# A change to a kernel

A Trainium2 kernel in Tile. Each change is traced through the code before it is run; then its result is given, and at the end why.

## The inputs

From the reference program:

~~~python
D_MODEL = 1024
BATCH = 1
SEQ = 512
DEPTH = 1
HEAD_DIM = 64
RWKV_HEADS = 8
ATTN_HEADS = 8
RWKV_WIDTH = RWKV_HEADS * HEAD_DIM
ATTN_WIDTH = ATTN_HEADS * HEAD_DIM
D_MIX = RWKV_WIDTH + ATTN_WIDTH
DECAY_RANK = 64
ICLR_RANK = 64
MOBA_BLOCK = 256
MOBA_TOPK = 3
Q_CHUNK = 32
RMS_EPS = 1e-6
GN_EPS = 64e-5
NEG = -1e30
N_RWKV_COLS = 3 * RWKV_WIDTH + DECAY_RANK + ICLR_RANK
N_ATTN_COLS = 3 * ATTN_WIDTH
D_IN_PROJ = N_RWKV_COLS + N_ATTN_COLS + D_MIX
RWKV_SPLITS = (RWKV_WIDTH, 2 * RWKV_WIDTH, 3 * RWKV_WIDTH, 3 * RWKV_WIDTH + DECAY_RANK)
kernel_name = "hymba_rwkv7_moba_alibi_sandwich"
_drawn_inputs = setup_inputs
def setup_inputs(seed: int = 0) -> dict:
    key = jax.random.key(seed)
    ks = jax.random.split(key, 16)
    L, D = DEPTH, D_MODEL
    nrm = jax.random.normal
    return {
        "x": nrm(ks[0], (BATCH, SEQ, D), jnp.float32),
        "g_pre": 1.0 + 0.05 * nrm(ks[1], (L, D), jnp.float32),
        "w_in": nrm(ks[2], (L, D, D_IN_PROJ), jnp.float32) * D ** -0.5,
        "tshift_mu": jax.random.uniform(ks[3], (L, N_RWKV_COLS), jnp.float32),
        "w0": jax.random.uniform(ks[4], (L, RWKV_WIDTH), jnp.float32, -6.0, 1.0),
        "w2": nrm(ks[5], (L, DECAY_RANK, RWKV_WIDTH), jnp.float32) * 0.5 * DECAY_RANK ** -0.5,
        "a0": 0.1 * nrm(ks[6], (L, RWKV_WIDTH), jnp.float32),
        "a2": nrm(ks[7], (L, ICLR_RANK, RWKV_WIDTH), jnp.float32) * 0.5 * ICLR_RANK ** -0.5,
        "k_k": 0.85 + 0.05 * nrm(ks[8], (L, RWKV_WIDTH), jnp.float32),
        "k_a": 1.0 + 0.05 * nrm(ks[9], (L, RWKV_WIDTH), jnp.float32),
        "r_k": 0.1 * nrm(ks[10], (L, RWKV_HEADS, HEAD_DIM), jnp.float32),
        "lnx_w": 1.0 + 0.05 * nrm(ks[11], (L, RWKV_WIDTH), jnp.float32),
        "lnx_b": 0.02 * nrm(ks[12], (L, RWKV_WIDTH), jnp.float32),
        "w_out": nrm(ks[13], (L, D_MIX, D), jnp.float32) * D_MIX ** -0.5,
        "g_post": 1.0 + 0.05 * nrm(ks[14], (L, D), jnp.float32),
    }
def setup_inputs(seed=0):
    import zlib
    import numpy as np
    out = dict(_drawn_inputs(seed))
    spreads = {}
    factors = {'w2': 3.408, 'lnx_b': 4.393}
    for name, (base, spread) in spreads.items():
        noise = np.random.default_rng([zlib.crc32(name.encode()), seed]).standard_normal(out[name].shape)
        drawn = base * np.exp(spread * noise) if base else spread * noise
        out[name] = __import__('jax').numpy.asarray(drawn.astype(out[name].dtype))
    for name, factor in factors.items():
        out[name] = (out[name] * factor).astype(out[name].dtype)
    return out
~~~

## The kernel

This version passes the check below. Lines that stand in the diff are not repeated here, as marked.

~~~python
import math
from contextlib import ExitStack
import concourse.bass as bass
import concourse.tile as tile
from concourse import mybir
from concourse.masks import make_identity
from concourse._compat import with_exitstack
F32 = mybir.dt.float32
F32R = mybir.dt.float32r
AF = mybir.ActivationFunctionType
ALU = mybir.AluOpType
AX = mybir.AxisListType
PSUM = bass.MemoryType.PSUM
DRAM = bass.MemoryType.DRAM
# ... lines 15 to 23 stand in the diff
GN_EPS = 64e-5
NEG = -1e30
HALF_DECAY = 0.5 * math.exp(-0.5)
MU, W0, A0, KK, KA, LNW, LNB, RK, GP = 0, 13, 17, 21, 25, 29, 33, 37, 41
NPRM = 49
@with_exitstack
def hybrid_layer(ctx, tc, x, g_pre, w_in, tshift_mu, w0, w2, a0, a2, k_k, k_a, r_k,
                 lnx_w, lnx_b, w_out, g_post, out):
    nc = tc.nc
# ... lines 33 to 70 stand in the diff
    bones = cst.tile([128, 128], F32, name="bones")
# ... lines 72 to 87 stand in the diff
    nc.vector.memset(eps[:, 0:1], RMS_EPS)
    nc.vector.memset(eps[:, 1:2], GN_EPS)
    dist = cst.tile([128, T], F32, name="dist")
    nc.gpsimd.iota(dist, pattern=[[1, T]], base=128 - T, channel_multiplier=-1,
                   allow_small_or_imprecise_dtypes=True)
# ... lines 93 to 99 stand in the diff
    nc.vector.tensor_scalar(omm, prm[:, MU:MU + 13], -1.0, 1.0, ALU.mult, ALU.add)
    hprm = cst.tile([128, 16], F32, name="hprm")
    nc.vector.tensor_scalar(hprm[:, 0:8], prm[:, W0:W0 + 8], 0.5, None, ALU.mult)
    nc.vector.tensor_scalar(hprm[:, 8:12], prm[:, KA:KA + 4], 0.5, None, ALU.mult)
# ... lines 104 to 140 stand in the diff
            for k in range(KT):
                nc.tensor.matmul(ps, w[:, k * 128:(k + 1) * 128], h[:, k, :], start=(n == 0), stop=(n == 23))
                n += 1
        return ps
    def shifted(c0, m, name):
        ps = proj(c0)
        t = t2(name)
# ... lines 148 to 160 stand in the diff
        thw = t2("thw")
        nc.scalar.activation(thw, ps, AF.Tanh, scale=0.5, bias=hprm[:, p:p + 1])
        ps = mps("ps_za")
        nc.tensor.matmul(ps, lora[64:128, 128 * p:128 * p + 128], wa[64:128, :], start=True, stop=True)
        tha = t2("tha")
# ... lines 166 to 390 stand in the diff
                nc.scalar.activation(PT[:, 0:n], ps[:, 0:n], AF.Copy)
            ps = mps("ps_o")
# ... lines 393 to 485 stand in the diff
def kernel(**inputs):
    import numpy as _np
    import concourse.bacc as _bacc
    import concourse.tile as _tile
    from concourse import mybir as _mybir
    from concourse.bass_utils import run_bass_kernel_spmd as _run
    nc = _bacc.Bacc("TRN2", target_bir_lowering=False, num_devices=1)
    arrays, args = {}, []
    for name in _INS:
        a = _np.ascontiguousarray(inputs[name])
        arrays[f"in_{name}_dram"] = a
        args.append(nc.dram_tensor(f"in_{name}_dram", a.shape, _mybir.dt.from_np(a.dtype), kind="ExternalInput").ap())
    for i, (shape, dtype) in enumerate(_OUTS):
        dt = _mybir.dt.from_np(_np.dtype(dtype))
        args.append(nc.dram_tensor(f"out_{i}_dram", shape, dt, kind="ExternalOutput").ap())
    with _tile.TileContext(nc) as tc:
        hybrid_layer(tc, *args)
    r = _run(nc, [arrays], core_ids=[0])
    got = tuple(r.results[0][f"out_{i}_dram"] for i in range(len(_OUTS)))
    return got[0]
~~~

## The check

Each version is built for the chip and then run in the instruction-level simulator with its race detector on. The run must end, and the outputs must be finite and agree with the reference within bounds. A version can fail by a data race, a semaphore race, a deadlock, NaN or inf, wrong values, a read of memory that it has not written, or a refusal by the build. The simulator fills memory that was never written with NaN and refuses most reads of bytes that still belong to an earlier tile. Tile gives a tile its slot at its first write; tiles of one tag take their slots in the order in which the code first writes them, while other ready work may be reordered; a deadlock over slots is found when the kernel is built.

## Change 1, to the kernel above

~~~diff
--- before.py
+++ after.py
@@ -15,9 +15,10 @@
 T = 512
 D = 1024
 HD = 64
-C = 32
+C = 64
 NCH = T // C
 NP = 4
+NH = 8
 KT = D // 128
 NB = T // 128
 RMS_EPS = 1e-6
@@ -33,38 +34,38 @@
     cst = ctx.enter_context(tc.tile_pool(name="cst", bufs=1))
     big = ctx.enter_context(tc.tile_pool(name="big", bufs=1))
     wp = ctx.enter_context(tc.tile_pool(name="wp", bufs=2))
-    tp = ctx.enter_context(tc.tile_pool(name="tp", bufs=12))
+    tp = ctx.enter_context(tc.tile_pool(name="tp", bufs=6))
     sm = ctx.enter_context(tc.tile_pool(name="sm", bufs=2))
-    dr = ctx.enter_context(tc.tile_pool(name="dr", bufs=2, space=DRAM))
+    dr = ctx.enter_context(tc.tile_pool(name="dr", bufs=1, space=DRAM))
     pp = ctx.enter_context(tc.tile_pool(name="pp", bufs=2, space=PSUM))
     pm = ctx.enter_context(tc.tile_pool(name="pm", bufs=3, space=PSUM))
     pc = ctx.enter_context(tc.tile_pool(name="pc", bufs=3, space=PSUM))
-    slots = {n: big.tile([128, 2048], F32, tag=n, name=n) for n in
-             ("AR0", "AR1", "Am0", "Am1", "BT0", "BT1", "BK", "UV", "V", "aq", "ak", "ya")}
+    names = ["Am0", "Am1", "Am2", "Am3", "AR0", "AR1", "BT0", "BT1", "UV0", "UV1", "BK", "BQ", "V", "qk"]
+    slots = {n: big.tile([128, 2048], F32, tag=n, name=n) for n in names}
     def slot(name, *dims):
         letters = "abcd"[:len(dims)]
         kw = dict(zip(letters, dims))
         return slots[name].rearrange(f"p ({' '.join(letters)}) -> p {' '.join(letters)}", **kw)
-    def t2(name, shape=(128, T), tag="t", bufs=7):
-        return tp.tile(list(shape), F32, tag=tag, name=name, bufs=bufs)
-    def mps(name, shape=(128, 512)):
-        return pm.tile(list(shape), F32, tag="m", name=name)
-    def cps(name, shape):
+    def reslot(name, *dims):
+        return big.tile([128, *dims], F32R, tag=name, name="r_" + name)
+    def t2(name, *dims):
+        return tp.tile([128, *(dims or (T,))], F32, tag="t", name=name)
+    def mps(name):
+        return pm.tile([128, 512], F32, tag="m", name=name)
+    def cps(name, *shape):
         return pc.tile(list(shape), F32, tag="c", name=name)
+    def small(name, *shape, bufs=2):
+        return sm.tile(list(shape), F32, name=name, tag=name, bufs=bufs)
     xt = x[0].rearrange("(b p) d -> p b d", p=128)
-    xsb = []
+    xsb = [slot(f"Am{b}", 2, D) for b in range(NB)]
     for b in range(NB):
-        xs = wp.tile([128, D], F32, tag="wraw", name="xs", bufs=2)
-        nc.sync.dma_start(xs, xt[:, b, :])
-        xsb.append(xs)
-    rows = cst.tile([NPRM, 128], F32, name="rows")
-    for src, at, n in ((tshift_mu, MU, 13), (w0, W0, 4), (a0, A0, 4), (k_k, KK, 4), (k_a, KA, 4),
-                       (lnx_w, LNW, 4), (lnx_b, LNB, 4), (g_pre, GP, 8)):
+        nc.sync.dma_start(xsb[b][:, 0, :], xt[:, b, :])
+    rows = t2("rows", 128)
+    for src, at, n in ((g_pre, GP, 8), (tshift_mu, MU, 13), (w0, W0, 4), (a0, A0, 4), (k_k, KK, 4),
+                       (k_a, KA, 4), (lnx_w, LNW, 4), (lnx_b, LNB, 4)):
         nc.sync.dma_start(rows[at:at + n, :], src[0].rearrange("(a p) -> a p", p=128))
     nc.sync.dma_start(rows[RK:RK + 4, :], r_k[0].rearrange("(a e) j -> a (e j)", e=2))
     lora = cst.tile([128, 512], F32, name="lora")
-    nc.sync.dma_start(lora[0:64, :], w2[0])
-    nc.sync.dma_start(lora[64:128, :], a2[0])
     win = w_in[0].rearrange("(k p) c -> p k c", p=128)
     ident = cst.tile([128, 128], F32, name="ident")
     make_identity(nc, ident)
@@ -72,16 +73,14 @@
     nc.vector.memset(bones, 0.0)
     nc.vector.memset(bones[0:64, 0:64], 1.0)
     nc.vector.memset(bones[64:128, 64:128], 1.0)
-    mask = cst.tile([128, 4, 32], F32, name="mask")
-    nc.vector.memset(mask, 0.0)
-    for g in range(4):
-        for half in range(2):
-            blk = mask[32 * g:32 * g + 32, 2 * half + (g % 2), :]
-            nc.vector.memset(blk, 1.0)
-            nc.gpsimd.affine_select(out=blk, in_=blk, pattern=[[1, 32]],
-                                    compare_op=ALU.is_gt if half == 0 else ALU.is_ge,
+    mask = cst.tile([128, 2, C], F32, name="mask")
+    nc.vector.memset(mask, 1.0)
+    for g in range(2):
+        for i, op in enumerate((ALU.is_gt, ALU.is_ge)):
+            blk = mask[64 * g:64 * g + 64, i, :]
+            nc.gpsimd.affine_select(out=blk, in_=blk, pattern=[[1, C]], compare_op=op,
                                     fill=0.0, base=0, channel_multiplier=-1)
-    keep = cst.tile([128, NCH, C], F32, name="keep")
+    keep = cst.tile([128, 2 * NCH, 32], F32, name="keep")
     nc.vector.memset(keep, 1.0)
     nc.vector.memset(keep[:, :, 0:1], 0.0)
     eps = cst.tile([128, 2], F32, name="eps")
@@ -93,7 +92,7 @@
     nc.gpsimd.affine_select(out=dist, in_=dist, pattern=[[-1, T]], compare_op=ALU.is_ge,
                             fill=256.0 * NEG, base=T - 128, channel_multiplier=1)
     ps = mps("ps_prm")
-    nc.tensor.transpose(ps[:, 0:NPRM], rows, ident[0:NPRM, 0:NPRM])
+    nc.tensor.transpose(ps[:, 0:NPRM], rows[0:NPRM, :], ident[0:NPRM, 0:NPRM])
     prm = cst.tile([128, NPRM], F32, name="prm")
     nc.vector.tensor_copy(prm, ps[:, 0:NPRM])
     omm = cst.tile([128, 13], F32, name="omm")
@@ -104,37 +103,28 @@
     nc.vector.tensor_scalar(hprm[:, 12:16], prm[:, KA:KA + 4], -0.5, 1.0, ALU.mult, ALU.add)
     def col(i):
         return prm[:, i:i + 1]
-    xhi = big.tile([128, KT, T], F32R, tag="xh", name="xhi", bufs=2)
-    xlo = big.tile([128, KT, T], F32R, tag="xh", name="xlo", bufs=2)
-    scaled = []
+    xhi = big.tile([128, KT, T], F32R, name="xhi")
+    xlo = big.tile([128, KT, T], F32R, name="xlo")
     for b in range(NB):
-        sq = slot(("AR0", "AR1")[b // 2], 2, D)[:, b % 2, :]
-        ss = sm.tile([128, 1], F32, name="ss", bufs=4)
-        nc.scalar.activation(sq, xsb[b], AF.Square, accum_out=ss)
-        rs = sm.tile([128, 1], F32, name="rs", bufs=4)
-        nc.scalar.activation(rs, ss, AF.Sqrt, scale=1.0 / D, bias=eps[:, 0:1])
-        rr = sm.tile([128, 1], F32, name="rr", bufs=4)
-        nc.vector.reciprocal(rr, rs)
-        xn = slot(("Am0", "Am1")[b // 2], 2, D)[:, b % 2, :]
-        nc.vector.tensor_scalar(xn, xsb[b], rr, None, ALU.mult)
-        scaled.append(xn)
+        ss = small("ss", 128, 1, bufs=4)
+        nc.scalar.activation(xsb[b][:, 1, :], xsb[b][:, 0, :], AF.Square, accum_out=ss)
+        nc.scalar.activation(ss, ss, AF.Sqrt, scale=1.0 / D, bias=eps[:, 0:1])
+        nc.vector.reciprocal(ss, ss)
+        nc.vector.tensor_scalar(xsb[b][:, 1, :], xsb[b][:, 0, :], ss, None, ALU.mult)
     for k in range(KT):
         ps = mps("ps_x")
         for b in range(NB):
-            nc.tensor.transpose(ps[:, b * 128:(b + 1) * 128], scaled[b][:, k * 128:(k + 1) * 128], ident)
+            nc.tensor.transpose(ps[:, b * 128:(b + 1) * 128], xsb[b][:, 1, k * 128:(k + 1) * 128], ident)
         nc.scalar.activation(xhi[:, k, :], ps, AF.Copy, scale=col(GP + k))
         nc.vector.scalar_tensor_tensor(xlo[:, k, :], ps, col(GP + k), xhi[:, k, :].bitcast(F32),
                                        ALU.mult, ALU.subtract)
-    def split_w(src):
-        raw = wp.tile([128, 1024], F32, tag="wraw", name="wraw", bufs=2)
-        nc.sync.dma_start(raw.rearrange("p (k c) -> p k c", k=src.shape[1]) if len(src.shape) == 3 else raw, src)
-        hi = wp.tile([128, 1024], F32R, tag="whi", name="whi", bufs=2)
-        lo = wp.tile([128, 1024], F32R, tag="wlo", name="wlo", bufs=2)
+    def proj(c0):
+        raw = wp.tile([128, 1024], F32, tag="wraw", name="wraw")
+        nc.sync.dma_start(raw.rearrange("p (k c) -> p k c", k=KT), win[:, :, c0:c0 + 128])
+        hi = wp.tile([128, 1024], F32R, tag="whi", name="whi")
+        lo = wp.tile([128, 1024], F32R, tag="wlo", name="wlo")
         nc.scalar.activation(hi, raw, AF.Copy)
         nc.gpsimd.tensor_sub(lo, raw, hi.bitcast(F32))
-        return hi, lo
-    def proj(c0):
-        hi, lo = split_w(win[:, :, c0:c0 + 128])
         ps = pp.tile([128, T], F32, tag="p", name="ps_proj")
         n = 0
         for w, h in ((hi, xhi), (hi, xlo), (lo, xhi)):
@@ -148,13 +138,19 @@
         nc.scalar.activation(t, ps, AF.Copy, scale=omm[:, m:m + 1])
         nc.vector.scalar_tensor_tensor(t[:, 1:T], ps[:, 0:T - 1], col(MU + m), t[:, 1:T], ALU.mult, ALU.add)
         return t
+    AR = [slot(f"AR{p // 2}", 2, NCH, 2, C)[:, p % 2] for p in range(NP)]
+    Am = [slot(f"Am{p}", 2, NCH, 2, C) for p in range(NP)]
+    BT = [slot(f"BT{p // 2}", 2, NCH, 128)[:, p % 2] for p in range(NP)]
+    UV = [slot(f"UV{c // 4}", 4, NH, HD)[:, c % 4] for c in range(NCH)]
+    dec = cst.tile([128, NP, NCH, 2], F32, name="dec")
+    nc.vector.memset(dec, 0.0)
+    for g in range(2):
+        nc.gpsimd.memset(slot(f"UV{g}", 2048)[0:64], 0.0)
+    bonus = [cst.tile([128, T], F32, name=f"bonus{p}") for p in range(NP)]
     wa = cst.tile([128, T], F32, name="wa")
-    lo_t = shifted(1536, 12, "lora_t")
-    nc.scalar.activation(wa[0:64, :], lo_t[0:64, :], AF.Tanh)
-    nc.vector.tensor_copy(wa[64:128, :], lo_t[64:128, :])
-    bonus = [None] * NP
-    yfeat = [None] * NP
-    def rwkv_prep(p, UV, q):
+    def flat(m):
+        return m.rearrange("p a b -> p (a b)")
+    def rwkv_prep(p):
         k = shifted(512 + 128 * p, 4 + p, "k")
         ps = mps("ps_zw")
         nc.tensor.matmul(ps, lora[0:64, 128 * p:128 * p + 128], wa[0:64, :], start=True, stop=True)
@@ -166,225 +162,231 @@
         nc.scalar.activation(tha, ps, AF.Tanh, scale=0.5, bias=hprm[:, 4 + p:5 + p])
         nc.vector.tensor_scalar(thw, thw, -HALF_DECAY, -HALF_DECAY, ALU.mult, ALU.add)
         L = t2("L")
-        nc.vector.tensor_tensor_scan(L, keep.rearrange("p a b -> p (a b)"), thw, 0.0, ALU.mult, ALU.add)
-        E = sm.tile([128, NCH, C + 1], F32, name="E", bufs=1)
-        nc.gpsimd.memset(E[:, :, 0:1], 1.0)
-        Lv = L.rearrange("p (a b) -> p a b", b=C)
-        nc.scalar.activation(E[:, :, 1:C + 1], Lv, AF.Exp)
+        nc.vector.tensor_tensor_scan(L, flat(keep), thw, 0.0, ALU.mult, ALU.add)
+        L4 = L.rearrange("p (c h t) -> p c h t", h=2, t=32)
+        hl = small("hl", 128, NCH, 1)
+        nc.vector.tensor_copy(hl, L4[:, :, 0, 31:32])
+        nc.vector.tensor_tensor(L4[:, :, 0, :], L4[:, :, 0, :], hl.to_broadcast([128, NCH, 32]), ALU.subtract)
+        dl = small("dl", 128, NCH, 1)
+        nc.vector.tensor_add(dl[:, 0:NCH - 1], L4[:, 0:NCH - 1, 1, 31:32], hl[:, 1:NCH])
+        for e in range(2):
+            h = slice(64 * e, 64 * e + 64)
+            nc.scalar.activation(dec[h, p, 0:NCH - 1, e], dl[h, 0:NCH - 1, 0], AF.Exp)
+        E = small("E", 128, NCH, C + 1, bufs=1)
+        nc.scalar.activation(E[:, :, 0:1], hl, AF.Exp, scale=-1.0)
+        nc.scalar.activation(E[:, :, 1:C + 1], L.rearrange("p (c t) -> p c t", t=C), AF.Exp)
         en = t2("en")
         nc.scalar.activation(en, L, AF.Exp, scale=-1.0)
-        dec = sm.tile([128, NCH], F32, name="dec", bufs=4)
-        nc.vector.tensor_copy(dec.rearrange("p (a b) -> p a b", b=1), E[:, :, C:C + 1])
         sq = t2("ksq")
         nc.scalar.activation(sq, k, AF.Square, scale=col(KK + p))
         ps = mps("ps_ss")
         for b in range(NB):
             nc.tensor.matmul(ps[:, 2 * b:2 * b + 2], sq[:, 128 * b:128 * b + 128], bones[:, 0:128:64],
                              start=True, stop=True)
-        n2 = sm.tile([128, 2 * NB], F32, name="n2", bufs=2)
+        n2 = small("n2", 128, 2 * NB)
         nc.vector.tensor_scalar(n2, ps[:, 0:2 * NB], 1e-24, None, ALU.max)
-        n1 = sm.tile([128, 2 * NB], F32, name="n1", bufs=2)
-        nc.scalar.activation(n1, n2, AF.Sqrt)
-        rn = t2("rn", (128, 2 * NB, 64))
-        nc.vector.reciprocal(n2, n1)
-        nc.vector.tensor_copy(rn, n2.unsqueeze(2).to_broadcast([128, 2 * NB, 64]))
+        nc.scalar.activation(n2, n2, AF.Sqrt)
+        nc.vector.reciprocal(n2, n2)
+        rn = t2("rn", 2 * NB, HD)
+        nc.vector.tensor_copy(rn, n2.unsqueeze(2).to_broadcast([128, 2 * NB, HD]))
         ps = mps("ps_rn")
         for b in range(NB):
-            nc.tensor.transpose(ps[:, 128 * b:128 * b + 128],
-                                rn[:, 2 * b:2 * b + 2, :].rearrange("p a b -> p (a b)"), ident)
+            nc.tensor.transpose(ps[:, 128 * b:128 * b + 128], flat(rn[:, 2 * b:2 * b + 2, :]), ident)
         kkn = t2("kkn")
         nc.vector.scalar_tensor_tensor(kkn, k, col(KK + p), ps, ALU.mult, ALU.mult)
+        v3 = lambda t: t.rearrange("p (c t) -> p c t", t=C)
+        BK = slot("BK", 2, NCH, 2, C)[:, p % 2]
+        nc.vector.scalar_tensor_tensor(AR[p][:, :, 0, :], v3(kkn), -1.0, E[:, :, 0:C], ALU.mult, ALU.mult)
+        nc.vector.tensor_mul(kkn, kkn, en)
         g = t2("g")
         nc.vector.tensor_scalar(g, tha, hprm[:, 8 + p:9 + p], hprm[:, 12 + p:13 + p], ALU.mult, ALU.add)
-        kp = t2("kp")
-        nc.vector.tensor_mul(kp, k, g)
+        nc.vector.tensor_mul(k, k, g)
         nc.vector.tensor_scalar(tha, tha, 0.5, 0.5, ALU.mult, ALU.add)
-        kb = t2("kb")
-        nc.vector.tensor_mul(kb, kkn, en)
+        nc.vector.tensor_mul(BK[:, :, 0, :], v3(kkn), v3(tha))
+        nc.vector.tensor_mul(BK[:, :, 1, :], v3(k), v3(en))
         r = shifted(128 * p, p, "r")
-        AR = slot(f"AR{q}", NCH, 4, C)
-        BK = slot("BK", NCH, 4, C)
-        v4 = lambda t: t.rearrange("p (a b) -> p a b", b=C)
-        for e in range(2):
-            h = slice(64 * e, 64 * e + 64)
-            for M in (AR, BK):
-                nc.gpsimd.memset(M[h, :, 1 - e:4:2, :], 0.0)
-            nc.vector.tensor_mul(BK[h, :, e, :], v4(kb)[h], v4(tha)[h])
-            nc.vector.tensor_mul(BK[h, :, 2 + e, :], v4(kp)[h], v4(en)[h])
-            nc.vector.scalar_tensor_tensor(AR[h, :, e, :], v4(kkn)[h], -1.0, E[h, :, 0:C], ALU.mult, ALU.mult)
-            nc.vector.tensor_mul(AR[h, :, 2 + e, :], v4(r)[h], E[h, :, 1:C + 1])
-        rk = t2("rk")
-        nc.vector.scalar_tensor_tensor(rk, r, col(RK + p), kp, ALU.mult, ALU.mult)
-        Am = slot(f"Am{q}", NCH, 4, C)
-        BT = slot(f"BT{q}", NCH, 128)
-        for c0 in range(0, NCH, 4):
-            ps = mps("ps_A")
-            for c in range(4):
-                nc.tensor.matmul(ps[:, 128 * c:128 * c + 128], BK[:, c0 + c].rearrange("p a b -> p (a b)"),
-                                 AR[:, c0 + c].rearrange("p a b -> p (a b)"), start=True, stop=True)
-            nc.vector.tensor_mul(Am[:, c0:c0 + 4].rearrange("p c a b -> p c (a b)"),
-                                 ps.rearrange("p (c n) -> p c n", c=4),
-                                 mask.rearrange("p a b -> p (a b)").unsqueeze(1).to_broadcast([128, 4, 128]))
+        nc.vector.tensor_mul(AR[p][:, :, 1, :], v3(r), E[:, :, 1:C + 1])
+        nc.vector.scalar_tensor_tensor(r, r, col(RK + p), k, ALU.mult, ALU.mult)
+        msk = flat(mask).unsqueeze(1).to_broadcast([128, 4, 128])
+        for c0 in (0, 4):
+            for e in range(2):
+                h = slice(64 * e, 64 * e + 64)
+                ps = mps("ps_A")
+                for c in range(4):
+                    nc.tensor.matmul(ps[:, 128 * c:128 * c + 128], flat(BK[h, c0 + c]), flat(AR[p][h, c0 + c]),
+                                     start=True, stop=True)
+                nc.vector.tensor_mul(Am[p][:, e, c0:c0 + 4].rearrange("p c a b -> p c (a b)"),
+                                     ps.rearrange("p (c n) -> p c n", c=4), msk)
             ps = mps("ps_BT")
             for c in range(4):
-                nc.tensor.transpose(ps[:, 128 * c:128 * c + 128],
-                                    BK[:, c0 + c].rearrange("p a b -> p (a b)"), ident)
-            nc.scalar.activation(BT[:, c0:c0 + 4, :], ps.rearrange("p (c n) -> p c n", c=4), AF.Copy)
+                nc.tensor.transpose(ps[:, 128 * c:128 * c + 128], flat(BK[:, c0 + c]), ident)
+            nc.scalar.activation(BT[p][:, c0:c0 + 4, :], ps.rearrange("p (c n) -> p c n", c=4), AF.Copy)
+        for hf in range(2):
+            d = slice(32 * hf, 32 * hf + 32)
+            nc.sync.dma_start(bd[hf, p].rearrange("n s t -> s n t"),
+                              Am[p][d, :, :, 0, d].rearrange("s e c t -> s (e c) t"))
         v = shifted(1024 + 128 * p, 8 + p, "v")
         ps = mps("ps_bon")
-        nc.tensor.matmul(ps, bones, rk, start=True, stop=True)
-        bonus[p] = cst.tile([128, T], F32, name=f"bonus{p}")
+        nc.tensor.matmul(ps, bones, r, start=True, stop=True)
         nc.vector.tensor_mul(bonus[p], ps, v)
         ps = mps("ps_vt")
         for b in range(NB):
             nc.tensor.transpose(ps[:, 128 * b:128 * b + 128], v[:, 128 * b:128 * b + 128], ident)
         pv = ps.rearrange("p (b e i) -> p b e i", b=NB, e=2)
-        for s in range(4):
-            for e in range(2):
-                dst = UV[64 + 32 * e:96 + 32 * e, s:NCH:4, q, :]
-                src = pv[32 * s:32 * s + 32, :, e, :]
-                if e:
+        for g in range(2):
+            uv = slot(f"UV{g}", 4, NH, HD)
+            for s in range(2):
+                dst = uv[64:128, s:4:2, 2 * p:2 * p + 2, :]
+                src = pv[64 * s:64 * s + 64, 2 * g:2 * g + 2]
+                if s:
                     nc.vector.tensor_copy(dst, src)
                 else:
                     nc.scalar.activation(dst, src, AF.Copy)
-        return AR, Am, BT, dec
-    def rwkv_inverse(ops):
-        bd = dr.tile([2, 2, NCH, C, C], F32, name="bd", tag="bd")
-        qd = dr.tile([2, 2, NCH, C, C], F32, name="qd", tag="qd")
-        for q in range(2):
+    bd = dr.tile([2, NP, 2 * NCH, 32, 32], F32, name="bd")
+    qd = dr.tile([2, NP, 2 * NCH, 32, 32], F32, name="qd")
+    td = dr.tile([NP, 2 * NCH, 32, 32], F32, name="td")
+    def rwkv_inverse():
+        BQ = slot("BQ", 2, 32, 32)
+        B, Q = BQ[:, 0], BQ[:, 1]
+        nc.sync.dma_start(flat(B), bd.rearrange("h p n s t -> (h p n) (s t)"))
+        tm = sm.tile([128, 240], F32, name="tm", bufs=1)
+        nc.vector.tensor_copy(Q, B)
+        nc.vector.memset(flat(Q)[:, 0:1024:33], 1.0)
+        for u in range(1, 31):
+            w = 31 - u
+            t = tm[:, 0:u * w].rearrange("n (s t) -> n s t", t=w)
+            nc.vector.tensor_mul(t, Q[:, 0:u, u:u + 1].to_broadcast([128, u, w]),
+                                 B[:, u:u + 1, u + 1:32].to_broadcast([128, u, w]))
+            nc.vector.tensor_add(Q[:, 0:u, u + 1:32], Q[:, 0:u, u + 1:32], t)
+        nc.sync.dma_start(qd.rearrange("h p n s t -> (h p n) (s t)"), flat(Q))
+        nc.vector.tensor_copy(B[0:64], Q[0:64].rearrange("n s t -> n t s"))
+        nc.sync.dma_start(td.rearrange("p n s t -> (p n) (s t)"), flat(B[0:64]))
+        QX = slot("BK", 2 * NH * NCH // 2, 32)
+        nc.sync.dma_start(QX[0:32], td.rearrange("p n s t -> s (p n) t"))
+        for p in range(NP):
+            for hf in range(2):
+                d = slice(32 * hf, 32 * hf + 32)
+                nc.sync.dma_start(Am[p][d, :, :, 0, d].rearrange("s e c t -> s (e c) t"),
+                                  qd[hf, p].rearrange("n s t -> s n t"))
+        for p in range(NP):
+            ps = mps("ps_x1")
             for e in range(2):
-                nc.sync.dma_start(bd[q, e].rearrange("c s t -> s c t"), ops[q][1][32 * e:32 * e + 32, :, e, :])
-        BQ = slot("BK", 2, C, C)
-        B, Q = BQ[0:64, 0], BQ[0:64, 1]
-        nc.sync.dma_start(B.rearrange("n s t -> n (s t)"), bd.rearrange("q e c s t -> (q e c) (s t)"))
-        tm = sm.tile([64, 256], F32, name="tm", bufs=1)
-        nc.vector.tensor_copy(Q, B)
-        nc.vector.memset(Q.rearrange("n s t -> n (s t)")[:, 0:C * C:C + 1], 1.0)
-        for u in range(1, C - 1):
-            w = C - 1 - u
-            t = tm[:, 0:u * w].rearrange("n (s t) -> n s t", t=w)
-            nc.vector.tensor_mul(t, Q[:, 0:u, u:u + 1].to_broadcast([64, u, w]),
-                                 B[:, u:u + 1, u + 1:C].to_broadcast([64, u, w]))
-            nc.vector.tensor_add(Q[:, 0:u, u + 1:C], Q[:, 0:u, u + 1:C], t)
-        nc.sync.dma_start(qd.rearrange("q e c s t -> (q e c) (s t)"), Q.rearrange("n s t -> n (s t)"))
-        for q in range(2):
+                for c in range(NCH):
+                    n = e * NCH + c
+                    nc.tensor.matmul(ps[32:64, 32 * n:32 * n + 32], Am[p][0:32, e, c, 0, 32:64],
+                                     QX[0:32, 16 * p + n, :], start=True, stop=True)
+            nc.vector.tensor_copy(QX[32:64, 16 * p:16 * p + 16, :],
+                                  ps[32:64].rearrange("s (n t) -> s n t", t=32))
+            ps = mps("ps_x2")
             for e in range(2):
-                nc.sync.dma_start(ops[q][1][32 * e:32 * e + 32, :, e, :], qd[q, e].rearrange("c s t -> s c t"))
-    def rwkv_chain(ops, UV, yt):
-        P = None
-        f = lambda m: m.rearrange("p a b -> p (a b)")
-        yp = None
+                for c in range(NCH):
+                    n = e * NCH + c
+                    nc.tensor.matmul(ps[0:32, 32 * n:32 * n + 32], QX[32:64, 16 * p + n, :],
+                                     Am[p][32:64, e, c, 0, 32:64], start=True, stop=True)
+            nc.scalar.activation(Am[p][0:32, :, :, 0, 32:64].rearrange("s e c t -> s (e c) t"),
+                                 ps[0:32].rearrange("s (n t) -> s n t", t=32), AF.Copy)
+    yt = slot("BK", NB, NH, HD)
+    def rwkv_chain():
+        P = [None, None]
         for c in range(NCH):
-            rp = cps("rp", [64, 2, HD])
-            for q in range(2):
-                AR, Am, BT, dec = ops[q]
-                nc.tensor.matmul(rp[:, q, :], f(Am[64:128, c, 0:2, :]), UV[64:128, c, q, :], start=True, stop=(P is None))
-                if P is not None:
-                    nc.tensor.matmul(rp[:, q, :], f(AR[:, c, 0:2, :]), P[:, q, :], start=False, stop=True)
-            rs = sm.tile([64, 2, HD], F32, name="rsb", bufs=2)
-            nc.scalar.activation(rs, rp, AF.Copy)
-            up = cps("up", [64, 2, HD])
-            for q in range(2):
-                nc.tensor.matmul(up[:, q, :], f(ops[q][1][0:64, c, 0:2, :]), rs[:, q, :], start=True, stop=True)
-            nc.vector.tensor_copy(UV[0:64, c, :, :], up)
-            if c < NCH - 1:
-                dp = cps("dp", [128, 2, HD])
-                Pn = sm.tile([128, 2, HD], F32, name="Pst", bufs=3)
-                for q in range(2):
-                    AR, Am, BT, dec = ops[q]
-                    nc.tensor.matmul(dp[:, q, :], BT[:, c, :], UV[:, c, q, :], start=True, stop=True)
-                    if P is None:
-                        nc.vector.tensor_scalar(Pn[:, q, :], dp[:, q, :], dec[:, c:c + 1], None, ALU.mult)
+            uv = UV[c]
+            for g in range(2):
+                hs = slice(4 * g, 4 * g + 4)
+                heads = [(h, 4 * g + h, 2 * g + h // 2, h % 2) for h in range(4)]
+                P0 = P[g]
+                rp = cps("rp", 64, 4, HD)
+                for i, h, p, e in heads:
+                    nc.tensor.matmul(rp[:, i, :], Am[p][:, e, c, 0, :], uv[:, h, :], start=(i == 0),
+                                     stop=(c == 0 and i == 3))
+                for q in range(2 if c else 0):
+                    nc.tensor.matmul(flat(rp[:, 2 * q:2 * q + 2, :]), AR[2 * g + q][:, c, 0, :], P0[:, q],
+                                     start=False, stop=(q == 1))
+                rs = small("rsb", 64, 4, HD, bufs=2)
+                nc.scalar.activation(rs, rp, AF.Copy)
+                up = cps("up", 64, 4, HD)
+                for i, h, p, e in heads:
+                    nc.tensor.matmul(up[:, i, :], Am[p][0:64, e, c, 0, :], rs[:, i, :], start=True, stop=True)
+                nc.vector.tensor_copy(uv[0:64, hs, :], up)
+                if c < NCH - 1:
+                    dp = cps("dp", 128, 2, 128)
+                    for q in range(2):
+                        nc.tensor.matmul(dp[:, q, :], BT[2 * g + q][:, c, :],
+                                         flat(uv[:, 4 * g + 2 * q:4 * g + 2 * q + 2, :]), start=True, stop=True)
+                    Pn = small(f"P{g}", 128, 2, 128, bufs=2)
+                    P4 = Pn.rearrange("p q (e i) -> p q e i", e=2)
+                    db = dec[:, 2 * g:2 * g + 2, c, :].unsqueeze(3).to_broadcast([128, 2, 2, HD])
+                    if c:
+                        nc.vector.tensor_add(Pn, dp, P0)
+                        nc.vector.tensor_mul(P4, P4, db)
                     else:
-                        Pd = sm.tile([128, HD], F32, name="Pd", bufs=2)
-                        nc.gpsimd.tensor_scalar(Pd, P[:, q, :], dec[:, c:c + 1], None, ALU.mult)
-                        nc.vector.scalar_tensor_tensor(Pn[:, q, :], dp[:, q, :], dec[:, c:c + 1], Pd,
-                                                       ALU.mult, ALU.add)
-            yp = cps("yp", [64, 2, HD])
-            o = 64 * (c % 2)
-            for q in range(2):
-                AR, Am, BT, dec = ops[q]
-                nc.tensor.matmul(yp[:, q, :], f(Am[:, c, 2:4, :]), UV[:, c, q, :], start=True, stop=(P is None))
-                if P is not None:
-                    nc.tensor.matmul(yp[:, q, :], f(AR[:, c, 2:4, :]), P[:, q, :], start=False, stop=True)
-            nc.scalar.activation(yt[o:o + 64, c // 2], yp, AF.Copy)
-            P = Pn
-            yield
-    def rwkv_norm(half, yt):
-        G = NB * 2
-        for c0 in range(0, NCH // 2, 4):
-            y = yt[:, c0:c0 + 4].rearrange("p c q i -> p (c q) i")
-            s1 = sm.tile([128, G], F32, name="s1", bufs=2)
-            nc.vector.tensor_reduce(s1, y, AX.X, ALU.add)
-            nc.vector.tensor_scalar(s1, s1, 1.0 / HD, None, ALU.mult)
-            nc.vector.tensor_sub(y, y, s1.unsqueeze(2).to_broadcast([128, G, HD]))
-            sq = t2("gsq", (128, G, HD), tag="n", bufs=1)
-            nc.scalar.activation(sq, y, AF.Square)
-            s2 = sm.tile([128, G], F32, name="s2", bufs=2)
-            nc.vector.tensor_reduce(s2, sq, AX.X, ALU.add)
-            nc.scalar.activation(s2, s2, AF.Sqrt, scale=1.0 / HD, bias=eps[:, 1:2])
-            nc.vector.reciprocal(s2, s2)
-            nc.vector.tensor_mul(y, y, s2.unsqueeze(2).to_broadcast([128, G, HD]))
-            ps = mps("ps_y")
-            for c in range(4):
-                nc.tensor.transpose(ps[:, 128 * c:128 * c + 128],
-                                    yt[:, c0 + c].rearrange("p q i -> p (q i)"), ident)
-            pv = ps.rearrange("p (c e t) -> p c e t", e=2, t=C)
-            for q in range(2):
-                p = 2 * half + q
-                yn = t2("yn", tag="n", bufs=1)
-                cs = slice(64 * c0, 64 * c0 + 256)
-                for e in range(2):
-                    h = slice(64 * e, 64 * e + 64)
-                    nc.scalar.activation(yn[h, cs].rearrange("p (c t) -> p c t", t=C),
-                                         pv[64 * q:64 * q + 64, :, e, :], AF.Identity,
-                                         scale=prm[h, LNW + p:LNW + p + 1], bias=prm[h, LNB + p:LNB + p + 1])
-                nc.vector.tensor_add(bonus[p][:, cs], yn[:, cs], bonus[p][:, cs])
-                yfeat[p] = bonus[p]
-    aq, ak = [None] * NP, [None] * NP
-    yfa = [None] * NP
-    def attn_v():
-        V = slot("V", NB, 512)
-        for p in range(NP):
-            ps = proj(2688 + 128 * p)
-            t = t2("va")
-            nc.scalar.activation(t, ps, AF.Copy)
-            ps = mps("ps_va")
-            for b in range(NB):
-                nc.tensor.transpose(ps[:, 128 * b:128 * b + 128], t[:, 128 * b:128 * b + 128], ident)
-            nc.vector.tensor_copy(V[:, :, 128 * p:128 * p + 128], ps.rearrange("p (b n) -> p b n", b=NB))
-            yield
-        yield V
+                        nc.vector.tensor_mul(P4, dp.rearrange("p q (e i) -> p q e i", e=2), db)
+                    P[g] = Pn
+                yp = cps("yp", 64, 4, HD)
+                for i, h, p, e in heads:
+                    nc.tensor.matmul(yp[:, i, :], Am[p][:, e, c, 1, :], uv[:, h, :], start=(i == 0),
+                                     stop=(c == 0 and i == 3))
+                for q in range(2 if c else 0):
+                    nc.tensor.matmul(flat(yp[:, 2 * q:2 * q + 2, :]), AR[2 * g + q][:, c, 1, :], P0[:, q],
+                                     start=False, stop=(q == 1))
+                nc.scalar.activation(yt[64 * (c % 2):64 * (c % 2) + 64, c // 2, hs, :], yp, AF.Copy)
+            if c % 2:
+                rwkv_norm(c // 2)
+    def rwkv_norm(b):
+        y = yt[:, b]
+        s1 = small("s1", 128, NH)
+        nc.vector.tensor_reduce(s1, y, AX.X, ALU.add)
+        nc.vector.tensor_scalar(s1, s1, 1.0 / HD, None, ALU.mult)
+        nc.vector.tensor_sub(y, y, s1.unsqueeze(2).to_broadcast([128, NH, HD]))
+        sq = t2("gsq", NH, HD)
+        nc.scalar.activation(sq, y, AF.Square)
+        s2 = small("s2", 128, NH)
+        nc.vector.tensor_reduce(s2, sq, AX.X, ALU.add)
+        nc.scalar.activation(s2, s2, AF.Sqrt, scale=1.0 / HD, bias=eps[:, 1:2])
+        nc.vector.reciprocal(s2, s2)
+        nc.vector.tensor_mul(y, y, s2.unsqueeze(2).to_broadcast([128, NH, HD]))
+    def rwkv_out(p):
+        ps = mps("ps_y")
+        for b in range(NB):
+            nc.tensor.transpose(ps[:, 128 * b:128 * b + 128], flat(yt[:, b, 2 * p:2 * p + 2, :]), ident)
+        yn = t2("yn")
+        nc.scalar.activation(yn, ps, AF.Identity, scale=col(LNW + p), bias=col(LNB + p))
+        nc.vector.tensor_add(bonus[p], yn, bonus[p])
+    V = slot("V", NB, 512)
+    qk = slot("qk", 2, 2, T)
+    ya = slot("BQ", NB, 512)
+    def attn_v(p):
+        ps = proj(2688 + 128 * p)
+        t = t2("va")
+        nc.scalar.activation(t, ps, AF.Copy)
+        ps = mps("ps_va")
+        for b in range(NB):
+            nc.tensor.transpose(ps[:, 128 * b:128 * b + 128], t[:, 128 * b:128 * b + 128], ident)
+        nc.vector.tensor_copy(V[:, :, 128 * p:128 * p + 128], ps.rearrange("p (b n) -> p b n", b=NB))
     def attn_qk(p):
         ps = proj(1664 + 128 * p)
-        aq[p] = qkb[0][:, p, :]
-        nc.scalar.activation(aq[p], ps, AF.Copy, scale=0.125)
-        yield
+        nc.scalar.activation(qk[:, p % 2, 0, :], ps, AF.Copy, scale=0.125)
         ps = proj(2176 + 128 * p)
-        ak[p] = qkb[1][:, p, :]
-        nc.vector.tensor_copy(ak[p], ps)
-        yield
-    def attn_head(h, V, ya):
+        nc.vector.tensor_copy(qk[:, p % 2, 1, :], ps)
+    def attn_head(h):
         p, e = h // 2, h % 2
         rg = slice(64 * e, 64 * e + 64)
-        bias = sm.tile([128, T], F32, name="bias", bufs=1)
+        q, k = qk[rg, p % 2, 0, :], qk[rg, p % 2, 1, :]
+        bias = t2("bias")
         nc.vector.tensor_scalar(bias, dist, 2.0 ** -(h + 1), None, ALU.mult)
         for b in range(NB):
             n = (b + 1) * 128
             ps = mps("ps_s")
-            nc.tensor.matmul(ps[:, 0:n], aq[p][rg, 128 * b:128 * b + 128], ak[p][rg, 0:n], start=True, stop=True)
-            S = t2("S", tag="s", bufs=4)
-            m = sm.tile([128, 1], F32, name="mx", bufs=4)
-            nc.vector.tensor_tensor_reduce(S[:, 0:n], ps[:, 0:n], bias[:, T - n:T], 1.0, -3.0e38,
-                                           ALU.add, ALU.max, m)
-            nc.vector.tensor_scalar(m, m, -1.0, None, ALU.mult)
-            su = sm.tile([128, 1], F32, name="su", bufs=4)
-            nc.scalar.activation(S[:, 0:n], S[:, 0:n], AF.Exp, bias=m, accum_out=su)
-            nc.vector.reciprocal(su, su)
+            nc.tensor.matmul(ps[:, 0:n], q[:, 128 * b:128 * b + 128], k[:, 0:n], start=True, stop=True)
+            S = t2("S")
+            m = small("mx", 128, 2, bufs=4)
+            nc.vector.tensor_tensor_reduce(S[:, 0:n], ps[:, 0:n], bias[:, T - n:T], -1.0, 3.0e38,
+                                           ALU.add, ALU.min, m[:, 0:1])
+            nc.scalar.activation(S[:, 0:n], S[:, 0:n], AF.Exp, scale=-1.0, bias=m[:, 0:1], accum_out=m[:, 1:2])
+            nc.vector.reciprocal(m[:, 1:2], m[:, 1:2])
             ps = mps("ps_pt")
             for j in range(b + 1):
                 nc.tensor.transpose(ps[:, 128 * j:128 * j + 128], S[:, 128 * j:128 * j + 128], ident)
-            PT = t2("PT", tag="s", bufs=4)
+            PT = t2("PT")
             if b % 2:
                 nc.vector.tensor_copy(PT[:, 0:n], ps[:, 0:n])
             else:
@@ -393,93 +395,92 @@
             for j in range(b + 1):
                 nc.tensor.matmul(ps[:, 0:HD], PT[:, 128 * j:128 * j + 128], V[:, j, 64 * h:64 * h + 64],
                                  start=(j == 0), stop=(j == b))
-            nc.vector.tensor_scalar(ya[:, b, 64 * h:64 * h + 64], ps[:, 0:HD], su, None, ALU.mult)
-            yield
-    gate = [None] * (2 * NP)
+            nc.vector.tensor_scalar(ya[:, b, 64 * h:64 * h + 64], ps[:, 0:HD], m[:, 1:2], None, ALU.mult)
+    def gate(i):
+        return slot(f"AR{i // 4}", 4, T)[:, i % 4]
     def gates(i):
         ps = proj(3200 + 128 * i)
         t = t2("gt")
         nc.scalar.activation(t, ps, AF.Tanh, scale=0.5)
-        gate[i] = gt[i // 4][:, i % 4, :]
-        nc.vector.scalar_tensor_tensor(gate[i], t, 1.0, ps, ALU.add, ALU.mult)
-    def run(gen):
-        for _ in gen:
-            pass
-    def half_prep(half):
-        UV = slot("UV", NCH, 2, HD)
-        ops = [rwkv_prep(2 * half + q, UV, q) for q in range(2)]
-        rwkv_inverse(ops)
-        return ops, UV
-    def half_chain(half, ops, UV, fill):
-        yt = wp.tile([128, NCH // 2, 2, HD], F32, tag="yt", name="yt", bufs=1)
-        for c, _ in enumerate(rwkv_chain(ops, UV, yt)):
-            for f in fill.get(c, []):
-                f()
-        rwkv_norm(half, yt)
-    h0 = half_prep(0)
-    gv = attn_v()
-    for _ in range(NP):
-        next(gv)
-    V = next(gv)
-    qkb = [slot("aq", NP, T), slot("ak", NP, T)]
-    for p in range(NP):
-        run(attn_qk(p))
-    half_chain(0, *h0, {})
-    h1 = half_prep(1)
-    gt = [slot("BK", 4, T), slot("aq", 4, T)]
-    ya = slot("ya", NB, 512)
-    for h in range(2 * NP):
-        run(attn_head(h, V, ya))
-    for i in range(2 * NP):
-        gates(i)
-    half_chain(1, *h1, {})
-    yhi = big.tile([128, KT, T], F32R, tag="xh", name="yhi", bufs=2)
-    ylo = big.tile([128, KT, T], F32R, tag="xh", name="ylo", bufs=2)
+        nc.vector.scalar_tensor_tensor(gate(i), t, 1.0, ps, ALU.add, ALU.mult)
+    yhi, ylo = [None] * 2, [None] * 2
     def gated(i, src):
         y = t2("yg")
-        nc.vector.scalar_tensor_tensor(y, src, 0.5, gate[i], ALU.mult, ALU.mult)
-        nc.scalar.activation(yhi[:, i, :], y, AF.Copy)
-        nc.gpsimd.tensor_sub(ylo[:, i, :], y, yhi[:, i, :].bitcast(F32))
-    for p in range(NP):
-        ps = mps("ps_ya")
-        for b in range(NB):
-            nc.tensor.transpose(ps[:, 128 * b:128 * b + 128], ya[:, b, 128 * p:128 * p + 128], ident)
-        gated(NP + p, ps)
-    for p in range(NP):
-        gated(p, yfeat[p])
-    who = [big.tile([128, 2, 1024], F32R, tag=n, name="who") for n in ("AR0", "AR1", "V", "BT0")]
-    wlo = [big.tile([128, 2, 1024], F32R, tag=n, name="wlo") for n in ("Am0", "Am1", "ak", "BT1")]
-    for k in range(KT):
-        raw = wp.tile([128, 1024], F32, tag="wraw", name="wor", bufs=2)
+        nc.vector.scalar_tensor_tensor(y, src, 0.5, gate(i), ALU.mult, ALU.mult)
+        nc.scalar.activation(yhi[i // 4][:, i % 4, :], y, AF.Copy)
+        nc.vector.tensor_sub(ylo[i // 4][:, i % 4, :], y, yhi[i // 4][:, i % 4, :].bitcast(F32))
+    who, wlo = [None] * 4, [None] * 4
+    def wout(k):
+        raw = wp.tile([128, 1024], F32, tag="wraw", name="wor")
         nc.sync.dma_start(raw, w_out[0, 128 * k:128 * k + 128, :])
+        if who[k // 2] is None:
+            who[k // 2] = reslot(f"Am{k // 2}", 2, 1024)
+            wlo[k // 2] = reslot(("BT0", "BT1", "UV0", "UV1")[k // 2], 2, 1024)
         hi, lo = who[k // 2][:, k % 2, :], wlo[k // 2][:, k % 2, :]
         nc.scalar.activation(hi, raw, AF.Copy)
         nc.gpsimd.tensor_sub(lo, raw, hi.bitcast(F32))
-    gpb = wp.tile([128, D], F32, tag="yt", name="gpb", bufs=1)
+    nc.sync.dma_start(lora[0:64, :], w2[0])
+    nc.sync.dma_start(lora[64:128, :], a2[0])
+    lt = shifted(1536, 12, "lora_t")
+    nc.scalar.activation(wa[0:64, :], lt[0:64, :], AF.Tanh)
+    nc.vector.tensor_copy(wa[64:128, :], lt[64:128, :])
+    for p in range(NP):
+        rwkv_prep(p)
+    rwkv_inverse()
+    for p in range(NP):
+        attn_v(p)
+    for p in range(2):
+        attn_qk(p)
+    rwkv_chain()
+    for h in range(4):
+        attn_head(h)
+    for p in range(2, NP):
+        attn_qk(p)
+    for p in range(NP):
+        rwkv_out(p)
+    for h in range(4, NH):
+        attn_head(h)
+    order = [4, 5, 6, 7, 0, 1, 2, 3]
+    for i in order:
+        gates(i)
+        wout(i)
+    gpb = wp.tile([128, D], F32, tag="wraw", name="gpb")
     nc.sync.dma_start(gpb, g_post.to_broadcast([128, D]))
-    order = [4, 5, 6, 7, 0, 1, 2, 3]
+    yhi[1], ylo[1] = reslot("V", 4, T), reslot("qk", 4, T)
+    for p in range(NP):
+        ps = mps("ps_ya")
+        for b in range(NB):
+            nc.tensor.transpose(ps[:, 128 * b:128 * b + 128], ya[:, b, 128 * p:128 * p + 128], ident)
+        gated(NP + p, ps)
+    yhi[0], ylo[0] = reslot("BK", 4, T), reslot("BQ", 4, T)
+    for p in range(NP):
+        gated(p, bonus[p])
     for b in range(NB):
-        xs = wp.tile([128, D], F32, tag="whi", name="xres", bufs=2)
+        xs = wp.tile([128, D], F32, tag="whi", name="xres")
         nc.sync.dma_start(xs, xt[:, b, :])
-        o = wp.tile([128, 2, 512], F32, tag="wlo", name="o", bufs=2)
-        st = sm.tile([128, 3], F32, name="st", bufs=2)
+        o = wp.tile([128, 2, 512], F32, tag="wlo", name="o")
+        st = small("st", 128, 3)
         for n in range(2):
-            ps = pp.tile([128, 512], F32, tag="p", name="ps_out")
+            if n:
+                ps = mps("ps_out")
+            else:
+                ps = pp.tile([128, 512], F32, tag="p", name="ps_out")
             i = 0
-            for y, ws in ((yhi, who), (ylo, who), (yhi, wlo)):
-                for k in order:
-                    nc.tensor.matmul(ps, y[:, k, 128 * b:128 * b + 128],
-                                     ws[k // 2][:, k % 2, 512 * n:512 * n + 512], start=(i == 0), stop=(i == 23))
-                    i += 1
+            for g in (1, 0):
+                for y, ws in ((yhi, who), (ylo, who), (yhi, wlo)):
+                    for k in range(4 * g, 4 * g + 4):
+                        nc.tensor.matmul(ps, y[g][:, k % 4, 128 * b:128 * b + 128],
+                                         ws[k // 2][:, k % 2, 512 * n:512 * n + 512],
+                                         start=(i == 0), stop=(i == 23))
+                        i += 1
             sq = t2("osq")
             nc.scalar.activation(sq, ps, AF.Square, accum_out=st[:, n:n + 1])
             nc.vector.tensor_mul(o[:, n, :], ps, gpb[:, 512 * n:512 * n + 512])
         nc.vector.tensor_add(st[:, 2:3], st[:, 0:1], st[:, 1:2])
         nc.scalar.activation(st[:, 2:3], st[:, 2:3], AF.Sqrt, scale=1.0 / D, bias=eps[:, 0:1])
         nc.vector.reciprocal(st[:, 2:3], st[:, 2:3])
-        nc.vector.scalar_tensor_tensor(o.rearrange("p a b -> p (a b)"), o.rearrange("p a b -> p (a b)"),
-                                       st[:, 2:3], xs, ALU.mult, ALU.add)
-        nc.sync.dma_start(out[0, 128 * b:128 * b + 128, :], o.rearrange("p a b -> p (a b)"))
+        nc.vector.scalar_tensor_tensor(flat(o), flat(o), st[:, 2:3], xs, ALU.mult, ALU.add)
+        nc.sync.dma_start(out[0, 128 * b:128 * b + 128, :], flat(o))
 _INS = ['x', 'g_pre', 'w_in', 'tshift_mu', 'w0', 'w2', 'a0', 'a2', 'k_k', 'k_a', 'r_k', 'lnx_w', 'lnx_b',
         'w_out', 'g_post']
 _OUTS = [((1, 512, 1024), 'float32')]
~~~

### Trace

1. Hunks, in the diff's order.
- Constants: `C` 32→64, so `NCH` = 8; `NH` = 8.
- Pools: `tp` has one tag "t" with 6 slots; 14 `big` slots of 8192 B; x lands in `Am0..3`; `rows` moves to tag "t".
- `mask` becomes [128,2,64]; `keep` stays 16×32.
- The transpose reads `rows[0:49]`.
- `xhi`, `xlo` become separate tiles; `ss` is updated in place.
- New views `AR`, `Am`, `BT`, `UV`; `dec` and `UV*[0:64]` are zeroed.
- `rwkv_prep`: decay referred to mid-chunk, per-head `ps_A`, DMA to `bd`. `rwkv_inverse`: 32-blocks joined by `ps_x1`, `ps_x2`. `rwkv_chain`: four heads per PSUM tile. Attention uses a negated min.
- Tail: new order, `reslot` on Am, BT, UV, V, qk, BK, BQ; `gpb` on "wraw".

2. Does SBUF fit? Bytes per partition, each tile padded to 32:
- cst: lora 2048, ident/bones/mask 1536, keep 2048, eps 32, dist 2048, prm 224, omm 64, hprm 64, dec 256, bonus 8192, wa 2048 = 18560.
- big: 14×8192 + 2×16384 = 147456. wp: 3×2×4096 = 24576. tp: 12288.
- sm: ss 128, hl 64, dl 64, E 2080, n2 64, tm 960, rsb 2048, P0/P1 4096, s1/s2 128, mx 128, st 64 = 9824.

The total is 212704. The Trainium skill, "SBUF — State Buffer", gives about 208 KiB usable, about 212,800 B, which leaves about 100 B. The same count on the old version gives 212608. PSUM stays 2+3+3 banks, and the "c" tiles are 1024 B each.

3. Slots of tag "t". `rows` and `lt` are read before the first prep needs them back. In `rwkv_prep`, k, thw, tha, L make 4; thw dies at the scan, L at `en`. The peak afterwards is k, tha, en, kkn, g: 5 of 6. `attn_head` holds bias, S, PT. `P{g}` has 2 slots: `Pn` of chunk c needs the slot of chunk c−2, last read by `yp` of chunk c−1, which is earlier code. No tile waits on a later one.

4. Reslots. Am, BT and UV are last read in `rwkv_chain`, before `wout`. V and qk are last read in `attn_head(7)`, BK (`yt`) in `rwkv_out`, BQ (`ya`) in the `ps_ya` transposes, all ahead of the `gated` writes. `gpb` is the last "wraw" tile. Every release precedes its claim in code order.

5. Unwritten reads? `rows` rows 0–13, 13–37, 37–41 and 41–49 are all loaded. `dl[:,0:7]` is written and only 0:7 is read. `rp` now contracts all 128 rows of `uv`; rows 0:64 come from `nc.gpsimd.memset(slot(f"UV{g}", 2048)[0:64], 0.0)` and get u only after `rp` of that chunk and group. Rows 64:128: chunk c = 2b+s, so g=0, s=1 fills c=1,3 and g=1, s=0 fills c=4,6, matching `s:4:2`. `tm` peaks at u·w = 15·16 = 240, exactly its width.

6. Decay. After the subtraction, L is the cumulative log decay minus its mid-chunk value, within ±32×0.607 = ±19.4. `E[:,:,0]` = exp(−hl) is the chunk start. Entries of `ps_A` reach e^38.8 before masking, finite in fp32, so the multiply by 0 gives 0. The state is P = S·exp(hl_c), and the next one is (P+dp)·exp(L_end + hl_{c+1}), which is `dl`; for c=6 it uses `hl[7]`. `dec[h,p,c,e]` is written only where the partition half equals e, so cross-head blocks of `Pn` are zeroed and `AR[...]` against `P0[:, q]` gives each head its own state. `AR` reads `kkn` and `r` before their in-place updates, and `k*g` follows `kkn`.

7. Inverse. With N strictly upper triangular, Q12 = Q11·N12·Q22. Rows 0:64 of `(h p n)` are hf=0, so `td` holds Q11ᵀ and `QX[s,n,t]` = Q11[t,s]. `ps_x1` gives out[j,i] = Σ N12[s,j]·Q11[i,s], the transpose of Q11·N12, on partitions 32:64. `ps_x2` contracts j with Q22, returned to `Am[p][32:64,…,0,32:64]` by the `qd` DMA, and writes over N12 after `ps_x1` has read it. The index `16*p+n` reaches 63 of 64. The merge `(e c)` has strides 1024 and 8×128, so it is regular. The lower-left block stays 0 from `mask`.

8. Accumulation in `rp` and `yp`: does `start=(i == 0)` leave stale sums? The Trainium skill, "PSUM — Partial Sum Buffer", states that a first matmul clears the bits of the whole bank in the quadrants it writes, and that later ones overwrite where the bit is clear. i=0 clears quadrants 0–1; i=1..3 overwrite columns 64–255; for c≥1 the two q matmuls add on set bits. Matmuls complete in program order by the same page. This is its listed idiom with disjoint columns. `up` and `dp` start on every matmul and never accumulate.

9. Row tiles in one bank. `ps_A` takes a fresh `mps` tile per e, so rows 0:64 and 64:128 never share a live tile. All `ps_x1` matmuls read rows 0:32, all `ps_x2` rows 32:64, all `up` rows 0:64; `rp`, `dp`, `yp` use K=128. Operand and output starts are 0, 32 or 64. No GpSimd instruction has a PSUM operand, and each Vector instruction takes one PSUM input (`dp` with `P0` or `db`).

10. Shared slots. BK holds prep operands, then `QX`, then `yt`; BQ holds B/Q, then `ya`; AR holds chain operands, then gates; `qk[:, p % 2]` is rewritten after heads 0–3. Each is one tile used in code order, so Tile draws the read-then-write edges; `bd`, `qd`, `td` are pool tiles as well. The diff removes no hand-written wait.

11. Attention. With scale −1 and a min seeded at 3e38, S = −(s+bias) and `m[:,0:1]` = −max, so `Exp(scale=-1.0, bias=m)` is exp(s+bias−max). This reading needs the scale applied ahead of the reduction; the Trainium skill does not say. Masked entries are at most 1.3e32 in size and exponentiate to 0.

12. Output. `yt[64*(c%2):, c//2]` is token-major, and `rwkv_out` transposes heads 2p, 2p+1 into channel order for `col(LNW + p)`. The final loop runs 2×3×4 = 24 matmuls, pairing `y[g][:, k % 4]` with `ws[k // 2][:, k % 2]`, as `gated` and `wout` stored them.

13. Weighing. No fault follows from the printed lines. The possible ones rank as: a build refusal over the margin of about 100 B, then an objection to the single-start groups, then wrong values from the scale order of step 11. The riskiest new access is the 128-row read of `uv` in `rp`, closed by the `UV{g}` memset. The version is expected to pass.

Verdict before the run: it passes the check (chance of passing: 66 in 100).

### Result

The version passed the check.

## Why change 1 passed

A near version failed with a data race:

~~~text
PsumBankConflict: PSUM bank conflict (core 0): PE WRITE(rp_1643) and the earlier PE WRITE(rp_1643) both use PSUM bank 6, partitions 0-31, and nothing orders them: the earlier instruction is PE instruction #896 and engine PE is only synchronized with PE instructions through #881. PSUM collision: two Tensor Engine matmuls from different row tiles (stationary operands at SBUF partitions 64 and 0, tiling mode 64x64) write the same PSUM bank quadrant (partitions 0-63 and 0-63) without ordering. The PE array runs different row tiles of one tiling mode concurrently; on trn2 this is NRT error 1004 (PSUM_COLLISION) at 4 or more fp32 columns per matmul and silently wrong sums at 1-2 columns.
[cut]
~~~

From that version to this one:

~~~diff
--- before.py
+++ after.py
@@ -143,5 +143,8 @@
     BT = [slot(f"BT{p // 2}", 2, NCH, 128)[:, p % 2] for p in range(NP)]
     UV = [slot(f"UV{c // 4}", 4, NH, HD)[:, c % 4] for c in range(NCH)]
-    dec = cst.tile([128, NP, NCH], F32, name="dec")
+    dec = cst.tile([128, NP, NCH, 2], F32, name="dec")
+    nc.vector.memset(dec, 0.0)
+    for g in range(2):
+        nc.gpsimd.memset(slot(f"UV{g}", 2048)[0:64], 0.0)
     bonus = [cst.tile([128, T], F32, name=f"bonus{p}") for p in range(NP)]
     wa = cst.tile([128, T], F32, name="wa")
@@ -167,5 +170,7 @@
         dl = small("dl", 128, NCH, 1)
         nc.vector.tensor_add(dl[:, 0:NCH - 1], L4[:, 0:NCH - 1, 1, 31:32], hl[:, 1:NCH])
-        nc.scalar.activation(dec[:, p, 0:NCH - 1], dl[:, 0:NCH - 1, 0], AF.Exp)
+        for e in range(2):
+            h = slice(64 * e, 64 * e + 64)
+            nc.scalar.activation(dec[h, p, 0:NCH - 1, e], dl[h, 0:NCH - 1, 0], AF.Exp)
         E = small("E", 128, NCH, C + 1, bufs=1)
         nc.scalar.activation(E[:, :, 0:1], hl, AF.Exp, scale=-1.0)
@@ -292,9 +297,9 @@
                 rp = cps("rp", 64, 4, HD)
                 for i, h, p, e in heads:
-                    nc.tensor.matmul(rp[:, i, :], Am[p][64:128, e, c, 0, :], uv[64:128, h, :],
-                                     start=True, stop=(c == 0))
-                    if c:
-                        j = slice(64 * e, 64 * e + 64)
-                        nc.tensor.matmul(rp[:, i, :], AR[p][j, c, 0, :], P0[j, i // 2, :], start=False, stop=True)
+                    nc.tensor.matmul(rp[:, i, :], Am[p][:, e, c, 0, :], uv[:, h, :], start=(i == 0),
+                                     stop=(c == 0 and i == 3))
+                for q in range(2 if c else 0):
+                    nc.tensor.matmul(flat(rp[:, 2 * q:2 * q + 2, :]), AR[2 * g + q][:, c, 0, :], P0[:, q],
+                                     start=False, stop=(q == 1))
                 rs = small("rsb", 64, 4, HD, bufs=2)
                 nc.scalar.activation(rs, rp, AF.Copy)
@@ -304,22 +309,24 @@
                 nc.vector.tensor_copy(uv[0:64, hs, :], up)
                 if c < NCH - 1:
-                    dp = cps("dp", 128, 2, HD)
-                    for i, h, p, e in heads:
-                        nc.tensor.matmul(dp[64 * e:64 * e + 64, i // 2, :], BT[p][:, c, 64 * e:64 * e + 64],
-                                         uv[:, h, :], start=True, stop=True)
-                    Pn = small(f"P{g}", 128, 2, HD, bufs=2)
-                    db = dec[:, 2 * g:2 * g + 2, c:c + 1].to_broadcast([128, 2, HD])
+                    dp = cps("dp", 128, 2, 128)
+                    for q in range(2):
+                        nc.tensor.matmul(dp[:, q, :], BT[2 * g + q][:, c, :],
+                                         flat(uv[:, 4 * g + 2 * q:4 * g + 2 * q + 2, :]), start=True, stop=True)
+                    Pn = small(f"P{g}", 128, 2, 128, bufs=2)
+                    P4 = Pn.rearrange("p q (e i) -> p q e i", e=2)
+                    db = dec[:, 2 * g:2 * g + 2, c, :].unsqueeze(3).to_broadcast([128, 2, 2, HD])
                     if c:
                         nc.vector.tensor_add(Pn, dp, P0)
-                        nc.vector.tensor_mul(Pn, Pn, db)
+                        nc.vector.tensor_mul(P4, P4, db)
                     else:
-                        nc.vector.tensor_mul(Pn, dp, db)
+                        nc.vector.tensor_mul(P4, dp.rearrange("p q (e i) -> p q e i", e=2), db)
                     P[g] = Pn
                 yp = cps("yp", 64, 4, HD)
                 for i, h, p, e in heads:
-                    nc.tensor.matmul(yp[:, i, :], Am[p][:, e, c, 1, :], uv[:, h, :], start=True, stop=(c == 0))
-                    if c:
-                        j = slice(64 * e, 64 * e + 64)
-                        nc.tensor.matmul(yp[:, i, :], AR[p][j, c, 1, :], P0[j, i // 2, :], start=False, stop=True)
+                    nc.tensor.matmul(yp[:, i, :], Am[p][:, e, c, 1, :], uv[:, h, :], start=(i == 0),
+                                     stop=(c == 0 and i == 3))
+                for q in range(2 if c else 0):
+                    nc.tensor.matmul(flat(yp[:, 2 * q:2 * q + 2, :]), AR[2 * g + q][:, c, 1, :], P0[:, q],
+                                     start=False, stop=(q == 1))
                 nc.scalar.activation(yt[64 * (c % 2):64 * (c % 2) + 64, c // 2, hs, :], yp, AF.Copy)
             if c % 2:
~~~

The easiest place to break is the PSUM tile `rp` in `rwkv_chain`, where one bank takes up to six matmuls. The rule comes from the message, and the Trainium skill, "PSUM — Partial Sum Buffer", agrees: writes from different row tiles of one tiling mode into one bank quadrant collide, and queue order does not separate them.

The near version wrote `rp[:, i, :]` from `Am[p][64:128, e, c, 0, :]` and, from c=1, from `AR[p][j, c, 0, :]` with `j` = 0:64 when e=0. These are 64×64 stationaries at partitions 64 and 0, both writing partitions 0-63, which matches the message on `rp_1643`; no other stationary written into `rp` starts at partition 0. Its `yp` alternated `j` between 0:64 and 64:128 too; the printed part of the message does not report that.

Here every `rp` and `yp` matmul contracts all 128 partitions: `Am[p][:, e, c, 0, :]` against `uv[:, h, :]`, and `AR[2 * g + q][:, c, 0, :]` against `P0[:, q]`. Two zero fills keep those sums right. The memset of `slot(f"UV{g}", 2048)[0:64]` cancels rows 0:64 in `rp`. `nc.vector.memset(dec, 0.0)` with `dec[h, p, 0:NCH - 1, e]` zeroes the cross-head blocks of `Pn`.

Each q matmul spans two heads' columns and comes after all four head matmuls, so all four head results must stay open; `start=(i == 0)` clears the bank's bits once. Behaviour on a chip: not run.

The trace in hindsight. Step 9 decided it ("`rp`, `dp`, `yp` use K=128"), with steps 5, 6 and 8 covering the two zero fills and the single start. The totals of step 2 recount to 212704 and 212608, the first leaving about 100 B; its padding to 32 B per tile was assumed. Step 11 rested on a guess, that the scale of `tensor_tensor_reduce` applies ahead of the min. The result settles all three doubts of step 13 for the build and the simulator: the space fits, the single-start groups are accepted, and the attention values agree. Step 13 left the row-tile collision out of its ranking, though the near version failed there.

To carry over. When a change puts several matmuls into one PSUM tile, list the start partition and row count of each stationary operand; two different row tiles of one tiling mode must not write the same bank quadrant unordered. Where the contraction is widened to 128 partitions to avoid that, check that the added rows meet written zeros.
